# A change to a kernel

A Trainium2 kernel in raw Bass. Each change is traced through the code before it is run; then its result is given, and at the end why.

## The inputs

From the reference program:

~~~python
D_MODEL = 1024
BATCH = 1
SEQ = 512
DEPTH = 2
GRID_W = 64
CTX_LEN = 256
HEAD_DIM = 64
ROPE_THETA = 10000.0
EPS = 1e-6
Q_BLOCK = 128
A_Q_HEADS = 8
A_KV_HEADS = 2
A_WIDTH = A_Q_HEADS * HEAD_DIM
A_KV_WIDTH = A_KV_HEADS * HEAD_DIM
B_WIDTH = D_MODEL // 2
B_WINDOWS = (2, 4, 8, 16)
B_GROUPS = len(B_WINDOWS)
B_GROUP_W = B_WIDTH // B_GROUPS
EVEN_IN = A_WIDTH + 2 * A_KV_WIDTH + B_WIDTH
EVEN_MIX = A_WIDTH + B_WIDTH
C_Q_HEADS = 16
C_KV_HEADS = 4
C_WIDTH = C_Q_HEADS * HEAD_DIM
C_KV_WIDTH = C_KV_HEADS * HEAD_DIM
ODD_IN = C_WIDTH + 2 * C_KV_WIDTH
WINDOW = 128
N_SIDE = WINDOW // Q_BLOCK
BAND_BLOCKS = 2 * N_SIDE + 1
BAND_LEN = BAND_BLOCKS * Q_BLOCK
FFN_HIDDEN = int(math.ceil(8 * D_MODEL / 3 / 256)) * 256
N_EVEN = (DEPTH + 1) // 2
N_ODD = DEPTH // 2
NORM_EPS = 1e-6
A_HEADS = 8
A_NOPE = 64
A_ROPE = 32
A_KV_RANK = 128
A_V_DIM = 64
A_SCALE = (A_NOPE + A_ROPE) ** -0.5
IDX_HEADS = 8
IDX_DIM = 64
TOPK_MAX = 256
B_HEADS = 4
B_QK_DIM = 64
C_HEADS = 16
def setup_inputs(seed=0):
    out = dict(first_inputs(seed))
    for name, value in second_inputs(seed + 1).items():
        if name != "x":
            out[name + "_2"] = value
    return out
def setup_inputs(seed=0):
    import zlib
    import numpy as np
    out = dict(_drawn_inputs(seed))
    spreads = {}
    factors = {'g_pre_mix': 2.685,
     'we_q_gain': 8.0,
     'we_k_gain': 8.0,
     'wo_sink': 64.0,
     'norm_mix_2': 6.447,
     'norm_ffn_2': 6.014,
     'norm_final_2': 8.096,
     'ev_kv_gain_2': 8.0,
     'ev_lambda_2': 7.579,
     'ev_subln_2': 8.0,
     'od_cmp_pe_2': 4.639}
    for name, (base, spread) in spreads.items():
        noise = np.random.default_rng([zlib.crc32(name.encode()), seed]).standard_normal(out[name].shape)
        drawn = base * np.exp(spread * noise) if base else spread * noise
        out[name] = __import__('jax').numpy.asarray(drawn.astype(out[name].dtype))
    for name, factor in factors.items():
        out[name] = (out[name] * factor).astype(out[name].dtype)
    return out
~~~

## The kernel

This version passes the check below. Parts that the changes do not touch are left out, as marked.

~~~python
import math
from contextlib import ExitStack, contextmanager
import numpy as np
import concourse.bass as bass
from concourse import mybir
F32 = mybir.dt.float32
F32R = mybir.dt.float32r
BF16 = mybir.dt.bfloat16
ALU = mybir.AluOpType
ACT = mybir.ActivationFunctionType
AX = mybir.AxisListType
P = 128
D = 1024
DC = D // P
SEQ = 512
CTX = 256
TOK = SEQ + CTX
# ... lines 18 to 29 left out
X_ONLY = [(0, SEQ)]
# ... lines 31 to 39 left out
    def __init__(self, eng, sem):
        self.eng, self.sem, self.n, self.i, self.per, self.base = eng, sem, 0, None, 0, 0
# ... lines 42 to 47 left out
    def link(self, ins):
        self.eng.wait_ge(self.sem, self.mark(ins))
# ... lines 50 to 64 left out
        self.sems = {}
# ... lines 66 to 69 left out
        self.stages = []
# ... lines 71 to 76 left out
    def reserve(self, name, n):
        self.sem(name)
        if name not in self.counted:
            self.counted.append(name)
            self.total[name] = 1
        base = self.total[name]
        self.total[name] = base + n
        return base
# ... lines 85 to 89 left out
    def at(self, name, shape, dt, offset):
        return self.nc.alloc_sbuf_tensor_at(name, shape, dt, offset=self.base0 + offset)
def flat(ap):
    return ap.rearrange("p a b -> p (a b)")
class Stage:
    def __init__(self, kit):
        self.kit = kit
        self.prev = self.next = None
        kit.stages.append(self)
# ... lines 99 to 106 left out
    def gpsimd(self, pool, chain):
        pass
class Start(Stage):
    def __init__(self, kit):
        super().__init__(kit)
        kit.reserve("w_lo_ready", 2)
        kit.reserve("slab_mm", 2)
        kit.reserve("psum_free0", 1)
        kit.reserve("psum_free1", 1)
        kit.reserve("o_free", 2)
    def gpsimd(self, pool, chain):
        k = self.kit
        ahead = {"w_lo_ready": 2, "slab_mm": 2, "psum_free0": 1, "psum_free1": 1, "o_free": 2}
# ... lines 120 to 130 stand in the diff
            src = self.shift.rearrange("p j c -> p c j")
            for at in self.shift_at:
                ins = act.activation(self.hi[:, :, at:at + 2], src if n == 2 else src.to_broadcast([P, DC, 2]), ACT.Copy)
            chain.link(ins)
    def dve_shift(self, dve):
        if self.shift is not None:
            n = self.shift.shape[1]
            src = self.shift.rearrange("p j c -> p c j")
            dve.wait_ge(self.kit.sems["pre_hi"], self.b["pre_hi"] + 1)
# ... lines 140 to 143 left out
    def act_hi(self, act, c, m=None):
        k = self.kit
        at = slice(c, c + 1) if isinstance(c, int) else bass.ds(c, 1)
        for j, (t0, t1) in enumerate(self.groups):
            ins = act.activation(self.hi[:, at, self.columns(t0, t1)], k.x[:, at, t0:t1], ACT.Identity, bias=0.0, scale=self.cols[:, j, at])
        ins.then_inc(k.sems["pre_hi"], 1)
    def dve_lo(self, dve, c):
        k = self.kit
        at = slice(c, c + 1) if isinstance(c, int) else bass.ds(c, 1)
        dve.wait_ge(k.sems["pre_hi"], c + (self.b["pre_hi"] + 1))
        for j, (t0, t1) in enumerate(self.groups):
            ins = dve.scalar_tensor_tensor(self.lo[:, at, self.columns(t0, t1)], k.x[:, at, t0:t1], self.cols[:, j, at], self.hi[:, at, self.columns(t0, t1)].bitcast(F32), ALU.mult, ALU.subtract)
        ins.then_inc(k.sems["pre_lo"], 1)
    def act_factor(self, act, chain):
        k, T = self.kit, self.T
        act.wait_ge(k.sems["mean_ready"], self.b["mean_ready"] + 1)
        inverse_root(act, chain, k, k.n_r[:, :T], flat(k.ps[:, 4:6])[:, :T]).then_inc(k.sems["r_ready"], 1)
class Modulation(Stage):
    TILES = 16
    def __init__(self, kit, w, cols_in, x_in, consts_in, rest_in, masks):
        super().__init__(kit)
        self.w, self.cols_in, self.x_in, self.consts_in, self.rest_in, self.masks = w, cols_in, x_in, consts_in, rest_in, masks
        for name in ("cols_in", "x_in", "consts_in", "rest_in", "silu_0", "silu_c", "mod_mm", "mod_row", "mod_turn", "mod_done", "x_sq", "x_acc"):
            kit.sem(name)
        for c in range(DC):
            kit.sem(f"mod_in{c}")
        self.pre = Pre(kit, kit.scale_mix[:, 0], kit.shift_mix[:, 0], X_CTX, kit.h_hi, kit.h_lo)
# ... lines 171 to 187 left out
    def gpsimd(self, pool, chain):
        k = self.kit
        pool.memset(k.silu_c[:], 0.0).then_inc(k.sems["silu_0"], 1)
        self.next.first_low(pool)
        pool.wait_ge(k.sems["rest_in"], 16 * len(self.rest_in))
# ... lines 193 to 225 left out
                means(pe, k, 4, k.n_acc, TOK).then_inc(k.sems["mean_ready"], 1)
# ... lines 227 to 240 left out
        tiles = lambda t: t[:, 0:self.TILES, :].rearrange("p (j b) m -> p j b m", b=4)
# ... lines 242 to 262 left out
class ModRows:
    def __init__(self, kit, w, first, count, per, groups, parts, gated=False):
        self.kit, self.w, self.first, self.per, self.groups, self.parts = kit, w, first, per, groups, parts
# ... lines 266 to 275 left out
    def load(self, act, m, i, e):
        k, s = self.kit, e % 2 if self.double else 0
        act.wait_ge(k.sems["mrow_done"], self.b_done + (m if not self.double else max(m - 1, 0) if isinstance(m, int) else m - 1))
# ... lines 279 to 282 left out
    def sums(self, dve, m, i, e):
# ... lines 284 to 297 left out
        at = slice(self.first, self.first + self.turns * self.per)
# ... lines 299 to 301 left out
        for l, name, groups in self.parts:
            modulated(k, dve, l, name, groups)
def spread_columns(pe, k, out, cols, g, width):
    n = P // g
    for i in range(width // P):
        for e in range(g):
            ins = pe.matmul(out[e * n:(e + 1) * n, i * P:(i + 1) * P], cols[:, i * g + e:i * g + e + 1].to_broadcast([P, n]), k.ident[:], start=True, stop=True)
    return ins
# ... lines 310 to 313 left out
def means(pe, k, bank, squares, T, start=True, stop=True):
    for g, (t0, t1) in enumerate(((0, SEQ), (SEQ, T))[:1 + (T > SEQ)]):
        ins = pe.matmul(k.ps[:, bank + g, 0:t1 - t0], k.ones[:], squares[:, t0:t1], start=start, stop=stop, skip_group_check=True)
    return ins
# ... lines 318 to 326 stand in the diff
        k, n = self.kit, self.T // P
        act.wait_ge(k.sems["y_mean"], self.b["y_mean"] + 1)
        act.activation(k.hn_col[:, 0:n], k.ps[:, 5, 0:n], ACT.Sqrt, bias=k.eps[:, 0:1]).then_inc(k.sems["y_std"], 1)
    def y_factor(self, dve):
        k, n = self.kit, self.T // P
        dve.wait_ge(k.sems["y_std"], self.b["y_std"] + 1)
        dve.reciprocal(k.hn_rcol[:, 0:n], k.hn_col[:, 0:n]).then_inc(k.sems["y_rcol"], 1)
    def y_spread(self, pe):
        k, n = self.kit, self.T // P
# ... lines 336 to 367 stand in the diff
        r = flat(k.ps[:, 6:8])
        self.y_factor(dve)
        dve.wait_ge(k.sems["y_rstd"], b["y_rstd"] + 1)
        for c in range(DC):
            for j, (t0, t1) in enumerate(self.groups):
                ins = dve.scalar_tensor_tensor(k.n_t[:, c % 2, t0:t1], k.y[:, c, t0:t1], self.cols[:, j, c:c + 1], r[:, t0:t1], ALU.mult, ALU.mult)
            ins.then_inc(k.sems["gate_t"], 1)
            if c == 1:
                self.pre.dve_shift(dve)
            if c >= 1:
# ... lines 378 to 386 stand in the diff
        self.src, self.cols, self.dst, self.T = src, cols, dst, SEQ
        kit.stages[-2].feed(self)
        self.b = {n: kit.reserve(n, 1) for n in ("y_mean", "y_std", "y_rcol", "y_rstd")}
# ... lines 390 to 393 left out
    def vector(self, dve, chain):
        k, b, T = self.kit, self.b, self.T
        r = flat(k.ps[:, 6:8])
        self.y_factor(dve)
        dve.wait_ge(k.sems["y_rstd"], b["y_rstd"] + 1)
        for c in range(DC):
            dve.scalar_tensor_tensor(self.dst[:, c], self.src[:, c, 0:T], self.cols[:, 0, c:c + 1], r[:, 0:T], ALU.mult, ALU.mult)
class Linear(Stage):
    def __init__(self, kit, w, hi, lo, groups, mode, dst=None, segs=None, side=None, rows=None, norm=None, post=None, tiles=None, close=False, latent=()):
# ... lines 403 to 409 stand in the diff
        self.M, self.KT, self.T = w.shape[0], w.shape[2] // P, groups[-1][1]
        self.shifted = norm is not None and norm.shift is not None
        self.halves = self.shifted and self.T == SEQ
        self.groups = [(0, SEQ // 2), (SEQ // 2, SEQ + 2)] if self.halves else ([(0, SEQ), (SEQ + 2, TOK + 4)] if norm.twice else [(0, SEQ), (SEQ, TOK + 2)]) if self.shifted else groups
        self.segs = segs or [(0, self.M, 1.0)]
        M = self.M
# ... lines 416 to 431 left out
        self.beside = beside
# ... lines 433 to 438 left out
    def columns(self, m):
        return [(0, SEQ // 2), (SEQ // 2, SEQ + 2)] if m in self.latent else self.groups
    def shift_sums(self, s):
# ... lines 442 to 451 stand in the diff
    def slot(self, e):
        return (self.n0 + e) % 2
    def slabs(self, eng, body, m0=0, m1=None):
# ... lines 455 to 471 left out
    def sync(self, sp):
        k = self.kit
        def load(m, i, e):
            s = self.slot(e)
            sp.wait_ge(k.sems["w_lo_ready"], m + (self.b_lo - 1))
            sp.dma_start(k.w_raw[:, s, 0:self.KT * P], (self.w[bass.ds(m, 1)] if not isinstance(m, int) else self.w[m:m + 1]).rearrange("o p n -> p (o n)")).then_inc(k.sems[f"raw_in{s}"], 16)
        self.slabs(sp, load)
    def high(self, act, m, i, e):
        k, s = self.kit, self.slot(e)
        act.wait_ge(k.sems[f"raw_in{s}"], self.turn(i, e) * 16 + 16)
        act.wait_ge(k.sems["slab_mm"], m + (self.b_mm - 1))
        act.activation(k.w_hi[:, s, 0:self.KT * P], k.w_raw[:, s, 0:self.KT * P], ACT.Copy).then_inc(k.sems["w_hi_ready"], 1)
# ... lines 484 to 486 left out
    def empty(self, eng, scale, m, e, last=False):
        k, s, T = self.kit, self.slot(e), self.T
        eng.wait_ge(k.sems["slab_mm"], m + (self.b_mm + 1))
        dst, src = self.tile(m), self.main(s).unsqueeze(1)
        tokens = self.tokens
        if self.norm:
# ... lines 493 to 496 left out
            if self.shifted:
                eng.tensor_scalar(k.b_col[:, e % 2, :], self.shift_sums(s), scale, None, ALU.mult).then_inc(k.sems["evicted"], 1)
            ins = eng.scalar_tensor_tensor(two(dst[:, 0, :]) if tokens is not self.tokens else dst, src, scale, r, ALU.mult, ALU.mult)
            if self.shifted:
                ins.then_inc(k.sems["evicted"], 1)
                eng.wait_ge(k.sems["evicted"], m * 2 + (self.b_ev + 2))
                eng.sem_inc(k.sems[f"psum_free{s}"], 1)
# ... lines 504 to 507 left out
            elif self.beside:
                ins.then_inc(k.sems["tile_out"], 1)
                eng.wait_ge(k.sems["tile_out"], m + (self.b_out + 1))
                eng.sem_inc(k.sems[f"psum_free{s}"], 1)
# ... lines 512 to 521 left out
            ins.then_inc(k.sems[f"psum_free{s}"], 1)
            return
        ins.then_inc(k.sems["tile_out"], 1)
        eng.wait_ge(k.sems["tile_out"], m + (self.b_out + 1))
# ... lines 526 to 536 stand in the diff
            self.first_high(act)
        if rows and self.mode != "gated":
            rows.load(act, 0, 0, 0)
# ... lines 540 to 542 left out
        elif self.feeds:
# ... lines 544 to 551 left out
                if rows:
                    rows.load(act, m + 2, i + 1, e + 2)
            self.slabs(act, body, 0, self.M - 2)
# ... lines 555 to 560 stand in the diff
                if isinstance(self.to, Gate) and e == 0:
                    self.to.next.high(act, 0, 0, 0)
            if self.post:
# ... lines 564 to 579 left out
    def gate(self, act, chain):
        k = self.kit
        pairs, T = self.M // 2, self.T
# ... lines 583 to 604 left out
    def low(self, pool, m, i, e):
        k, s = self.kit, self.slot(e)
        pool.wait_ge(k.sems["w_hi_ready"], m + (self.b_hi + 1))
        ins = pool.tensor_tensor(k.w_lo[:, s, 0:self.KT * P], k.w_raw[:, s, 0:self.KT * P], k.w_hi[:, s, 0:self.KT * P].bitcast(F32), ALU.subtract)
        ins.then_inc(k.sems["w_lo_ready"], 1)
    def first_low(self, pool):
        self.low(pool, 0, 0, 0)
        self.low(pool, 1, 0, 1)
    def gpsimd(self, pool, chain):
# ... lines 614 to 620 left out
        if self.beside:
            for m in range(self.M, self.M + 2):
                self.beside.gpsimd(pool, m)
# ... lines 624 to 630 stand in the diff
            if not isinstance(step, tuple):
                step()
                continue
# ... lines 634 to 648 left out
    def tensor(self, pe):
        k = self.kit
        self.products(pe)
        if self.to:
            pe.wait_ge(k.sems["sq_used"], self.b_sum + self.M - 1)
# ... lines 654 to 656 left out
            pe.wait_ge(k.sems["sq_ready"], self.b_sq + self.M)
            column_means(pe, k, k.f_sq[:, (self.M - 1) % 2], self.T, start=False).then_inc(k.sems["y_mean"], 1)
    def products(self, pe):
        k = self.kit
        def tile(m, i, e, parts=None, wait=lambda part, c: None):
# ... lines 662 to 665 left out
            for g, (t0, t1) in enumerate(self.columns(m) if self.latent else self.groups):
                low = g > 0
                for n, (part, c) in enumerate(parts):
                    w, h = ((k.w_hi, self.hi), (k.w_hi, self.lo), (k.w_lo, self.hi))[part]
                    if part == 2 and not low:
                        pe.wait_ge(k.sems["w_lo_ready"], m + (self.b_lo + 1))
                        low = True
# ... lines 673 to 682 left out
        a, K = self.prev, self.KT
        if isinstance(a, Split):
            def wait(part, c):
                if c in a.chunks and part == 0:
                    pe.wait_ge(k.sems["split_hi"], a.b + a.chunks.index(c) + 1)
                if c in a.chunks and part == 1:
                    pe.wait_ge(k.sems["split_lo"], a.b_lo + a.chunks.index(c) + 1)
            order = [c for c in range(K) if c not in a.chunks] + a.chunks
            tile(0, 0, 0, [(part, c) for part in (0, 2, 1) for c in order], wait)
            self.slabs(pe, tile, 1)
            return
        hi_in = lambda c: (lambda: pe.wait_ge(k.sems["pre_hi"], self.norm.b["pre_hi"] + c + 1))
# ... lines 695 to 704 stand in the diff
            return
        if a and a.post:
            def sums():
                pe.wait_ge(k.sems["sq_used"], a.b_sum + a.M)
                means(pe, k, 4, k.n_acc, self.T).then_inc(k.sems["mean_ready"], 1)
            first, last = range(K // 2), range(K // 2, K)
            order = [x for c in first for x in (hi_in(c), (0, 0, c), (0, 2, c), lo_in(c), (0, 1, c))]
# ... lines 712 to 717 left out
        if a and a.mode == "gated":
            made = lambda n: (lambda: pe.wait_ge(k.sems["act_ready"], a.b_act + n))
            order = [made(K - 1)] + [(0, part, c) for part in range(3) for c in range(K - 1)]
# ... lines 721 to 726 left out
    def vector(self, dve, chain):
        k, T = self.kit, self.T
        if self.norm:
            dve.wait_ge(k.sems["r_ready"], self.norm.b["r_ready"] + 1)
        if self.mode == "gated":
            r = self.like(k.n_r)
            gate, up = self.slot(0), self.slot(1)
            tokens = self.tokens if self.shifted else [(0, T)]
            with chain.loop(self.M // 2, 4 + (2 if self.shifted else 0)) as p:
# ... lines 736 to 739 left out
                dve.sem_inc(k.sems[f"psum_free{gate}"], 1)
# ... lines 741 to 758 left out
                dve.tensor_tensor(k.act_lo[:, at, :T], k.f_t[:, :T].unsqueeze(1), k.act_hi[:, at, :T].bitcast(F32), ALU.subtract).then_inc(k.sems["act_ready"], 1)
# ... lines 760 to 762 left out
                self.rows.finish(dve, chain)
            return
        if self.side:
# ... lines 766 to 771 stand in the diff
                self.empty(dve, scale, m, e)
                if self.rows:
                    self.rows.sums(dve, m, i, e)
# ... lines 775 to 789 left out
class Rope(Stage):
    def __init__(self, kit, t, m0, m1, rot, table, hi=None, lo=None, lo0=0, T=SEQ):
        super().__init__(kit)
        self.t, self.m0, self.n, self.rot, self.table = t, m0, m1 - m0, rot, table
        self.hi, self.lo, self.lo0, self.T = hi, lo, lo0, T
# ... lines 795 to 799 left out
    def turns(self, eng, body, chain=None, per=0):
# ... lines 801 to 807 left out
    def at(self, m, first=None):
        first = self.m0 if first is None else first
        return bass.ds(m + first, 1) if not isinstance(m, int) else slice(first + m, first + m + 1)
    def before(self, eng, name, base, m, lag):
        if not isinstance(m, int) or m >= lag:
            eng.wait_ge(self.kit.sems[name], m + (base + 1 - lag))
# ... lines 814 to 819 left out
    def gpsimd(self, pool, chain):
        k = self.kit
        def body(m, e):
            self.before(pool, "rot_sum", self.b_a, m, 2)
            pool.tensor_tensor(k.rot_c[:, e % 2, :].unsqueeze(1), self.t[:, self.at(m), 0:SEQ], self.table[:, 0, :].unsqueeze(1), ALU.mult).then_inc(k.sems["rot_cos"], 1)
        self.turns(pool, body)
    def scalar(self, act, chain):
        k, T = self.kit, self.T
# ... lines 828 to 836 left out
    def vector(self, dve, chain):
        k, T = self.kit, self.T
        def low(m, e):
            dve.wait_ge(k.sems["rot_hi"], m + (self.b_h + 1))
            dve.tensor_tensor(self.lo[:, self.at(m, self.lo0), 0:T], k.rot_q[:, e % 2, 0:T].unsqueeze(1), self.hi[:, self.at(m), 0:T].bitcast(F32),
                              ALU.subtract).then_inc(k.sems["rot_done"], 1)
# ... lines 843 to 869 left out
class RopeBeside:
    BANKS = (4, 5, 6)
    def __init__(self, kit, linear, rot, table, rot_c, tiles):
        self.kit, self.linear, self.rot, self.table, self.rot_c = kit, linear, rot, table, rot_c
        self.tiles = tiles
        linear.attach(self)
        self.b = {name: kit.reserve(name, len(tiles)) for name in ("rot_mm", "rot_cos", "rot_sum", "rot_done")}
        self.b["rot_hi"] = kit.reserve("rot_hi", sum("lo" in tile for tile in tiles))
    def at(self, s):
        for n, tile in enumerate(self.tiles):
            if tile["slab"] == s:
                return n
        return None
# ... lines 883 to 885 left out
        return sum("lo" in tile for tile in self.tiles[:n + 1])
    def bank(self, n):
# ... lines 888 to 900 left out
    def gpsimd(self, pool, m):
        n = self.at(m - 2)
        if n is None:
            return
        self.is_out(pool, m - 2)
        if n >= 2:
            pool.wait_ge(*self.count("rot_sum", n - 1))
        pool.tensor_tensor(self.rot_c[:, n % 2, :], self.src(n), self.tiles[n].get("table", self.table)[:, 0, :], ALU.mult).then_inc(self.kit.sems["rot_cos"], 1)
# ... lines 909 to 913 left out
            if "lo" in tile:
                dve.wait_ge(*self.count("rot_hi", self.split_no(n)))
                if tile["hi"].shape[-1] > SEQ:
                    dve.tensor_tensor(tile["lo"][:, SEQ:], self.linear.tile(m - 2)[:, 0, SEQ:], tile["hi"][:, SEQ:].bitcast(F32), ALU.subtract)
                dve.tensor_tensor(tile["lo"][:, 0:SEQ], self.bank(n), tile["hi"][:, 0:SEQ].bitcast(F32), ALU.subtract).then_inc(S["rot_done"], 1)
# ... lines 919 to 927 left out
            dve.tensor_tensor(self.bank(n) if "lo" in tile else self.src(n), self.bank(n), self.rot_c[:, n % 2, :], ALU.add).then_inc(S["rot_sum"], 1)
    def scalar(self, act, chain, m):
        n = self.at(m - 3)
        if n is None or "lo" not in self.tiles[n]:
# ... lines 932 to 936 left out
        if tile["hi"].shape[-1] > SEQ:
            act.activation(tile["hi"][:, SEQ:], self.linear.tile(m - 3)[:, 0, SEQ:], ACT.Copy)
        act.activation(tile["hi"][:, 0:SEQ], self.bank(n), ACT.Copy).then_inc(self.kit.sems["rot_hi"], 1)
class WindowBeside(RopeBeside):
    BATCHES = [(0, 0, 4), (0, 4, 6), (1, 0, 4), (1, 4, 6)]
    def __init__(self, kit, linear, rot, table, rot_c, tiles, first_v, v_tok):
        super().__init__(kit, linear, rot, table, rot_c, tiles)
        self.first_v, self.v_tok = first_v, v_tok
        self.b_turned, self.b_tok = kit.reserve("v_turned", 4), kit.reserve("v_tok_in", 4)
# ... lines 946 to 951 left out
        for n, (j, t0, t1) in enumerate(self.BATCHES):
# ... lines 953 to 964 left out
        for n, (j, t0, t1) in enumerate(self.BATCHES):
# ... lines 966 to 968 left out
class CompressBeside(RopeBeside):
    GATES, MAIN, SMALL = slice(0, 192), slice(192, 320), slice(320, 384)
    def __init__(self, kit, linear, rot, table, rot_c, tiles, w1, w1_in, first_v, toks):
        super().__init__(kit, linear, rot, table, rot_c, tiles)
        self.w1, self.w1_in, self.first_v, self.toks = w1, w1_in, first_v, toks
        self.b_dbl = kit.dma_count("doubled", 8)
        self.b2 = {name: kit.reserve(name, n) for name, n in (
            ("gate_sig", 1), ("gate_turned", 1), ("gates_in", 1), ("comp_mm", 2), ("comp_pe", 2), ("comp_gel", 2), ("comp_out_mm", 2), ("comp_out", 2),
            ("v_turned", 4), ("v_tok_in", 4))}
# ... lines 978 to 1033 left out
    def scalar(self, act, chain, m):
# ... lines 1035 to 1049 left out
        if m in (10, 11):
# ... lines 1051 to 1054 left out
            act.activation(k.gel[:, :, 0:CMP_N], self.bank7(self.MAIN).rearrange("p (g n) -> p g n", n=32)[:, :, 0:CMP_N], ACT.Gelu_apprx_tanh,
                           bias=k.pe_term[:, kind:kind + 1]).then_inc(S["comp_gel"], 1)
# ... lines 1057 to 1098 left out
    def tile(self, m):
        return self.linear.tile(m)[:, 0, :]
# ... lines 1101 to 1180 left out
    def gpsimd(self, pool, m):
        if m == 2:
            pool.wait_ge(self.kit.sems["side_in"], self.loaded)
        super().gpsimd(pool, m)
# ... lines 1185 to 1244 left out
class Transposes(Stage):
    def __init__(self, kit, batches):
        super().__init__(kit)
        self.batches = batches
        self.b_t = kit.reserve("tp_ready", len(batches))
        self.b_f = kit.reserve("tp_free", len(batches))
        self.b_h = kit.reserve("tp_hi", sum(1 for b in batches if b[3]))
    def bank(self, n):
        return 2 + n % 4
    def tensor(self, pe):
        k = self.kit
        for n, (blocks, parts, _, _) in enumerate(self.batches):
            if n >= 4:
                pe.wait_ge(k.sems["tp_free"], self.b_f + n - 3)
            for src, col in blocks:
                rows, cols = src.shape[0], src.shape[1]
# ... lines 1261 to 1264 left out
        for n, (_, parts, _, high) in enumerate(self.batches):
# ... lines 1266 to 1270 left out
        for n, (_, parts, out, high) in enumerate(self.batches):
# ... lines 1272 to 1278 left out
    def __init__(self, kit, J, batches, scores, tiles, slots, pv, prepare, marks, finish, pt, spread=False, sink=None, unroll=False, queries=None):
# ... lines 1280 to 1286 left out
        self.tiles, self.slots, self.pv, self.prepare, self.marks, self.finish = tiles, slots, pv, prepare, marks, finish
# ... lines 1288 to 1298 left out
    def turns(self, eng, body, chain=None, per=0):
# ... lines 1300 to 1310 left out
    def steps(self, eng, unit, batch, chain=None, per=0):
# ... lines 1312 to 1481 left out
class PairAttend(Stage):
    def __init__(self, kit, J, scores, pv, prepare, finish, pt, one=False, spread=False, adds=None):
# ... lines 1484 to 1498 left out
        at = 8 * (p // QT % 2) + 2 * (p % QT)
# ... lines 1500 to 1503 left out
    def bank(self, p, a):
# ... lines 1505 to 1591 left out
    def gpsimd(self, pool, chain):
        if not self.adds:
            return
        for b in range(self.B):
            pool.wait_ge(*self.count("part_ready", b + 1))
            self.adds(pool, b).then_inc(self.kit.sems["part_used"], 1)
class PadKeys(Stage):
    def __init__(self, kit, jobs):
        super().__init__(kit)
        self.jobs = jobs
    def scalar(self, act, chain):
        for dst, hi, lo in self.jobs:
# ... lines 1604 to 1606 left out
        for dst, hi, lo in self.jobs:
            for a, b in ((0, 0), (1, 1), (0, 1)):
                dve.tensor_copy(dst[64 * b:64 * b + 64, a, 1, :], lo[64 * a:64 * a + 64])
    def gpsimd(self, pool, chain):
        for dst, hi, lo in self.jobs:
            for part, src in enumerate((hi, lo)):
                pool.tensor_copy(dst[0:64, 1, part, :], src[64:128])
class Load(Stage):
    def __init__(self, kit, loads, wait=True):
        super().__init__(kit)
        self.wait = wait
        self.loads = loads
        self.b = kit.side_in
        kit.side_in += 16 * len(loads)
        kit.sem("side_in")
# ... lines 1622 to 1627 left out
    def __init__(self, kit, steps):
        super().__init__(kit)
        self.steps = steps
# ... lines 1631 to 1633 left out
    def __init__(self, kit, tiles, n, T):
        super().__init__(kit)
        self.tiles, self.n, self.T, self.g = tiles, n, T, P // n
        self.block = kit.block2[:, 0:P:HD] if n == HD else kit.ones[:, 0:1]
        c = len(tiles)
        self.b = {s: kit.reserve(s, m) for s, m in (("hn_sq", c), ("hn_sum", c), ("hn_std", 1), ("hn_rstd", 1), ("hn_spread", c), ("hn_done", c))}
    def col(self, i, q):
        at = (i * (self.T // P) + q) * self.g
        return slice(at, at + self.g)
    def scalar(self, act, chain):
        k, S, T = self.kit, self.kit.sems, self.T
# ... lines 1645 to 1652 left out
        k, S, T = self.kit, self.kit.sems, self.T
# ... lines 1654 to 1666 left out
        k, S, T = self.kit, self.kit.sems, self.T
# ... lines 1668 to 1674 left out
    def __init__(self, kit, jobs):
        super().__init__(kit)
        self.jobs = jobs
        self.b_m = kit.reserve("job_mm", len(jobs))
        self.b_f = kit.reserve("job_free", len(jobs))
        self.b_h = kit.reserve("job_hi", sum(1 for j in jobs if j[2]))
    def tensor(self, pe):
        k, S = self.kit, self.kit.sems
        for n, (mms, out, high) in enumerate(self.jobs):
# ... lines 1684 to 1690 left out
        for n, (_, out, high) in enumerate(self.jobs):
# ... lines 1692 to 1696 left out
        for n, (_, out, high) in enumerate(self.jobs):
# ... lines 1698 to 1728 left out
class CmpAttend(Stage):
    def __init__(self, kit, q0):
        super().__init__(kit)
        self.q0 = q0
        self.b = {s: kit.reserve(s, 8) for s in ("cs_mm", "cs_sub", "cs_exp", "cs_p", "cs_tr", "cs_pa", "cs_pb", "cs_pv", "cs_out")}
# ... lines 1734 to 1771 left out
    def vector(self, dve, chain):
# ... lines 1773 to 1775 left out
        def shift(n):
# ... lines 1777 to 1781 left out
        def normalise(n):
# ... lines 1783 to 1785 left out
            first = self.head(n, 0) * 3
# ... lines 1787 to 1803 left out
    def scalar(self, act, chain):
# ... lines 1805 to 1811 left out
        for n in range(8):
# ... lines 1813 to 1815 left out
            act.activation(k.c_pt[0:32, 2 * (n % 2) + 1, :], k.ps[0:32, 5, :], ACT.Copy).then_inc(S["cs_pb"], 1)
class Split(Stage):
    def __init__(self, kit, tiles, in_place=False, chunks=()):
        super().__init__(kit)
        self.chunks = list(chunks)
        self.tiles, self.in_place = tiles, in_place
        self.b = kit.reserve("split_hi", len(tiles))
        self.b_lo = kit.reserve("split_lo", len(tiles))
    def scalar(self, act, chain):
        k, S = self.kit, self.kit.sems
        for n, (src, hi, lo) in enumerate(self.tiles):
# ... lines 1827 to 1833 left out
            act.activation(hi, src, ACT.Copy).then_inc(S["split_hi"], 1)
    def gpsimd(self, pool, chain):
        if self.next:
            self.next.first_low(pool)
    def vector(self, dve, chain):
        k, S = self.kit, self.kit.sems
        for n, (src, hi, lo) in enumerate(self.tiles):
# ... lines 1841 to 1843 left out
    def __init__(self, kit, out, src):
        super().__init__(kit)
        self.out, self.src = out, src
        kit.sem("stored")
# ... lines 1848 to 1851 left out
    def __init__(self, kit, act_part):
        super().__init__(kit)
        self.act_part = act_part
    def scalar(self, act, chain):
        self.act_part(act, chain)
def memory(kit):
    H, A, Y, TMP, W, C = 24576, 73984, 123136, 147712, 160000, 184576
    k, at = kit, kit.at
# ... lines 1860 to 1862 left out
    k.ha = (at("ha_hi", [P, DC, SEQ], F32R, H), at("ha_lo", [P, DC, SEQ], F32R, H + 16384))
    k.hb = (at("hb_hi", [P, DC, SEQ], F32R, H + 32768), at("hb_lo", [P, DC, SEQ], F32R, Y))
    k.n_r = at("n_r", [P, TOK], F32, TMP + 9216)
# ... lines 1866 to 1871 stand in the diff
    k.f_sq = at("f_sq", [P, 2, TOK], F32, TMP)
    k.n_acc = at("n_acc", [P, TOK], F32, TMP + 6144)
    k.w_raw = at("w_raw", [P, 2, KMAX * P], F32, W)
# ... lines 1875 to 1879 left out
    k.n_sq = at("n_sq", [P, 2, TOK], F32, A)
# ... lines 1881 to 1899 left out
    k.mean = at("mean", [P, 4, TOK], F32, A + 46080)
# ... lines 1901 to 1923 left out
    def small(name, shape, dt=F32):
        size = int(np.prod(shape[1:])) * (2 if dt == BF16 else 4)
        t = at(name, shape, dt, c[0])
        c[0] += -(-size // 32) * 32
        return t
    k.c_x = at("c_x", [P, D], F32, C + 8 * SEQ)
    k.table = small("table", [P, 2, 2, SEQ])
    k.ident, k.ones, k.rot_a, k.rot_b, k.block2 = (small(n, [P, P]) for n in ("ident", "ones", "rot_a", "rot_b", "block2"))
    k.masks = small("masks", [P, 6, P], BF16)
    k.masks_f = at("masks_f", [P, 6, P], F32, TMP)
    k.ident_b, k.causal, k.band_l, k.band_r = (k.masks[:, n, :] for n in range(4))
    k.cmp_mask = flat(k.masks[:, 4:6, :]).rearrange("p (q n) -> p q n", n=64)
# ... lines 1936 to 1941 stand in the diff
    k.scale_mix, k.scale_ffn, k.gate_mix, k.gate_ffn, k.shift_mix, k.shift_ffn = (
        small(n, [P, 2, 2, DC]) for n in ("scale_mix", "scale_ffn", "gate_mix", "gate_ffn", "shift_mix", "shift_ffn"))
    k.gains2 = small("gains2", [P, 5, 1, DC])
# ... lines 1945 to 1979 left out
def split_out(k, h, chunk, cols, scale=None):
    T, (h_hi, h_lo) = cols, h
    s = scale if scale is not None else 1.0
    def high(act, psum):
        return act.activation(h_hi[:, chunk, T[0]:T[1]], psum, ACT.Copy, scale=s)
    def low(dve, psum):
        hi = h_hi[:, chunk, T[0]:T[1]].bitcast(F32)
        if scale is None:
            return dve.tensor_tensor(h_lo[:, chunk, T[0]:T[1]], psum, hi, ALU.subtract)
        return dve.scalar_tensor_tensor(h_lo[:, chunk, T[0]:T[1]], psum, scale, hi, ALU.mult, ALU.subtract)
    return high, low
def plan(k, d):
    ds = lambda j, at=0, n=1: slice(at + j, at + j + n) if isinstance(j, int) else bass.ds(j + at, n)
# ... lines 1993 to 2002 left out
    first = Modulation(k, d["w_mod"], [(k.c_cols[:], d["c_cols"])], [(k.x[:, :, 0:SEQ], d["x"]), (k.x[:, :, SEQ:TOK], d["ctx"])], consts, rest, (k.masks[:], k.masks_f[:]))
    def rows(first, count, per, groups, parts, gated=False):
        return ModRows(k, d["w_mod_rows"], first, count, per, groups, parts, gated)
    def ffn(l, groups, h, norm, beside={}, post=None):
# ... lines 2007 to 2015 left out
    def queries(hi, lo, tile, lo_tile, col0=0, width=256):
# ... lines 2017 to 2021 left out
        for c, t0, width in regions:
# ... lines 2023 to 2075 left out
    def pool_job(g):
# ... lines 2077 to 2079 left out
        high, low = split_out(k, (k.h_hi, k.h_lo), 4 + g, (0, TOK), k.pool_scale[:, g:g + 1])
# ... lines 2081 to 2100 left out
        tiles, regions, masks = window_tiles(qi), [], []
# ... lines 2102 to 2152 left out
    def latent_out(dve, o, b):
        first = 4 + 4 * turns2[b // 2][0] + 2 * turns2[b // 2][1]
# ... lines 2155 to 2183 left out
    pre = Pre(k, k.gains2[:, 2], None, X_ONLY, *k.hb)
    Linear(k, d["ev_out"], *k.ha, X_ONLY, "add", k.x, post=pre)
    odd = Pre(k, k.gains2[:, 1], None, X_ONLY, *k.ha)
    ffn(2, X_ONLY, k.hb, pre, post=odd)
# ... lines 2188 to 2198 left out
        hi, lo = keys_at[2 * kind + grp]
        return paired_scores(pe, s, qi, k.q_hi[:, 4 * grp + j, :], k.lo_3[:, 4 * grp + j, :], k.qkv2_hi[:, hi, :], k.lo_3[:, lo, :])
    def gated(dve, chain, rinv, probs, turn, qi):
        kind, grp, j = turns3[turn]
        first = (8 * grp + j) * 3 + kind + 1
# ... lines 2204 to 2223 left out
    pre = Pre(k, k.gains2[:, 3], None, X_ONLY, *k.hb)
# ... lines 2225 to 2228 left out
def uv_job(k, c, w_in):
# ... lines 2230 to 2234 left out
    high, low = split_out(k, k.ha, c, (0, SEQ))
# ... lines 2236 to 2240 left out
        k.ps = ctx.enter_context(nc.psum_tensor("ps", [P, 8, 512], F32))
# ... lines 2242 to 2281 left out
def slabs(w, cols=None, rows=None):
# ... lines 2283 to 2323 left out
        for t0, t1 in ((0, SEQ), (SEQ, TOK)):
# ... lines 2325 to 2363 left out
    at = np.cumsum([0, 512, 256, 128, 32, 512, 64, 8, 512, 512, 512])
# ... lines 2365 to 2401 left out
~~~

## The check

Each version is built for the chip and then run in the instruction-level simulator with its race detector on. The run must end, and the outputs must be finite and agree with the reference within bounds. A version can fail by a data race, a semaphore race, a deadlock, NaN or inf, wrong values, a read of memory that it has not written, or a refusal by the build. The simulator fills memory that was never written with NaN and refuses most reads of bytes that still belong to an earlier tile.

## Change 1, to the kernel above

~~~diff
--- before.py
+++ after.py
@@ -120,11 +120,11 @@
         for name in k.counted:
             pool.sem_inc(k.sems[name], 1 + ahead.get(name, 0))
 class Pre:
-    def __init__(self, kit, cols, shift, groups, hi, lo, twice=False):
+    def __init__(self, kit, cols, shift, groups, hi, lo, twice=False, mean=True):
         self.kit, self.cols, self.shift, self.groups, self.hi, self.lo, self.twice = kit, cols, shift, groups, hi, lo, twice
         self.T = groups[-1][1]
         self.shift_at = (SEQ, TOK + 2) if twice else (self.T,)
-        self.b = {n: kit.reserve(n, c) for n, c in (("pre_hi", DC), ("pre_lo", DC), ("mean_ready", 1), ("r_ready", 1))}
+        self.b = {n: kit.reserve(n, c) for n, c in (("pre_hi", DC), ("pre_lo", DC), ("mean_ready", int(mean)), ("r_ready", 1))}
     def act_shift(self, act, chain):
         if self.shift is not None:
             n = self.shift.shape[1]
@@ -318,9 +318,9 @@
 def inverse_root(act, chain, k, out, mean):
     chain.link(act.activation(out, mean, ACT.Ln, bias=k.eps[:, 0:1]))
     return act.activation(out, out, ACT.Exp, scale=-0.5)
-def column_means(pe, k, squares, T, start=True, stop=True):
+def column_means(pe, k, squares, T, start=True, stop=True, bank=5, at=0):
     for q in range(T // P):
-        ins = pe.matmul(k.ps[:, 5, q:q + 1], squares[:, q * P:(q + 1) * P], k.ones[:, 0:1], start=start and q == 0, stop=stop, skip_group_check=True)
+        ins = pe.matmul(k.ps[:, bank, at + q:at + q + 1], squares[:, q * P:(q + 1) * P], k.ones[:, 0:1], start=start and q == 0, stop=stop, skip_group_check=True)
     return ins
 class RootColumns:
     def y_root(self, act):
@@ -336,32 +336,82 @@
         pe.wait_ge(k.sems["y_rcol"], self.b["y_rcol"] + 1)
         spread_columns(pe, k, flat(k.ps[:, 6:8]), k.hn_rcol[:, 0:n], 1, self.T).then_inc(k.sems["y_rstd"], 1)
 class Gate(Stage, RootColumns):
+    SELF, CROSS = 0, 8
     def __init__(self, kit, groups, cols, norm_cols, shift, hi, lo, twice=False):
         super().__init__(kit)
-        self.groups, self.cols, self.T = groups, cols, groups[-1][1]
+        self.groups, self.cols, self.T, self.n = groups, cols, groups[-1][1], groups[-1][1] // P
+        self.ahead = kit.stages[-2].rows is None
         kit.stages[-2].feed(self)
-        self.b = {n: kit.reserve(n, c) for n, c in (("y_mean", 1), ("y_std", 1), ("y_rcol", 1), ("y_rstd", 1), ("gate_t", DC), ("gate_x", DC), ("sq_ready", DC), ("sq_used", DC - 1))}
-        self.pre = Pre(kit, norm_cols, shift, groups, hi, lo, twice)
+        self.b = {n: kit.reserve(n, c) for n, c in (("y_mean", 1), ("y_std", 1), ("y_rcol", 1), ("y_rstd", 1), ("gate_t", DC), ("gate_x", DC),
+                                                    ("s_mean", 1), ("x_mean", 1), ("x_std", 1), ("x_rcol", 1), ("x_rstd", 1))}
+        if not self.ahead:
+            self.b.update({n: kit.reserve(n, c) for n, c in (("x_sq_ready", DC), ("x_sq_used", DC - 1))})
+        self.pre = Pre(kit, norm_cols, shift, groups, hi, lo, twice, mean=False)
     def tensor(self, pe):
+        k, T, a = self.kit, self.T, self.kit.stages[self.kit.stages.index(self) - 1]
+        if not self.ahead:
+            self.y_spread(pe)
+            return
+        column_means(pe, k, k.s1_acc, T, bank=4, at=self.SELF)
         self.y_spread(pe)
+        pe.wait_ge(k.sems["s1_ready"], a.b_s1 + a.M)
+        column_means(pe, k, k.s1_sq[:, (a.M - 1) % 2], T, start=False, bank=4, at=self.SELF)
+        column_means(pe, k, k.s2_acc, T, start=False, bank=4, at=self.CROSS)
+        pe.wait_ge(k.sems["s_op"], a.b_s + 3 * (a.M - 1) + 1)
+        column_means(pe, k, k.s2_p, T, start=False, bank=4, at=self.CROSS).then_inc(k.sems["s_mean"], 1)
     def pe_squares(self, pe, c):
         k = self.kit
-        pe.wait_ge(k.sems["sq_ready"], self.b["sq_ready"] + c + 1)
-        means(pe, k, 4, k.n_sq[:, c % 2], self.T, c == 0, c == DC - 1).then_inc(k.sems["sq_used"] if c < DC - 1 else k.sems["mean_ready"], 1)
+        pe.wait_ge(k.sems["x_sq_ready"], self.b["x_sq_ready"] + c + 1)
+        column_means(pe, k, k.n_sq[:, c % 2], self.T, start=(c == 0), bank=4, at=self.SELF).then_inc(k.sems["x_sq_used"] if c < DC - 1 else k.sems["s_mean"], 1)
+    def x_spread(self, pe):
+        k = self.kit
+        pe.wait_ge(k.sems["x_rcol"], self.b["x_rcol"] + 1)
+        spread_columns(pe, k, flat(k.ps[:, 4:6]), k.hn_rcol[:, 8:8 + self.n], 1, self.T).then_inc(k.sems["x_rstd"], 1)
+    def x_square(self, dve, chain):
+        k, n = self.kit, self.n
+        r, s, sums = k.hn_rcol[:, 0:n], k.s_col[:, 0:n], lambda at: k.ps[:, 4, at:at + n]
+        dve.wait_ge(k.sems["s_mean"], self.b["s_mean"] + 1)
+        if not self.ahead:
+            dve.tensor_copy(s, sums(self.SELF)).then_inc(k.sems["x_mean"], 1)
+            return
+        t = k.hn_col[:, 16:16 + n]
+        chain.link(dve.tensor_tensor(t, sums(self.SELF), r, ALU.mult))
+        chain.link(dve.tensor_tensor(t, t, sums(self.CROSS), ALU.add))
+        chain.link(dve.tensor_tensor(t, t, r, ALU.mult))
+        chain.link(dve.tensor_tensor(s, s, t, ALU.add))
+        dve.tensor_scalar(s, s, 0.0, None, ALU.max).then_inc(k.sems["x_mean"], 1)
+    def x_root(self, act):
+        k, n = self.kit, self.n
+        act.wait_ge(k.sems["x_mean"], self.b["x_mean"] + 1)
+        act.activation(k.hn_col[:, 8:8 + n], k.s_col[:, 0:n], ACT.Sqrt, bias=k.eps[:, 0:1]).then_inc(k.sems["x_std"], 1)
+    def x_reciprocal(self, dve):
+        k, n = self.kit, self.n
+        dve.wait_ge(k.sems["x_std"], self.b["x_std"] + 1)
+        dve.reciprocal(k.hn_rcol[:, 8:8 + n], k.hn_col[:, 8:8 + n]).then_inc(k.sems["x_rcol"], 1)
+    def x_factor(self, act):
+        k, T = self.kit, self.T
+        act.wait_ge(k.sems["x_rstd"], self.b["x_rstd"] + 1)
+        act.activation(k.n_r[:, :T], flat(k.ps[:, 4:6])[:, :T], ACT.Copy).then_inc(k.sems["r_ready"], 1)
     def scalar(self, act, chain):
         k, T, b = self.kit, self.T, self.b
         self.y_root(act)
-        self.next.high(act, 1, 0, 1)
         self.pre.act_shift(act, chain)
         for c in range(DC):
             act.wait_ge(k.sems["gate_x"], b["gate_x"] + c + 1)
-            if c < DC - 1:
+            if self.ahead or c < DC - 1:
                 self.pre.act_hi(act, c)
-            if c >= 2:
-                act.wait_ge(k.sems["sq_used"], b["sq_used"] + c - 1)
-            act.activation(k.n_sq[:, c % 2, :T], k.x[:, c, :T], ACT.Square, scale=D ** -0.5).then_inc(k.sems["sq_ready"], 1)
-        self.pre.act_hi(act, DC - 1)
-        self.pre.act_factor(act, chain)
+            if not self.ahead:
+                if c >= 2:
+                    act.wait_ge(k.sems["x_sq_used"], b["x_sq_used"] + c - 1)
+                act.activation(k.n_sq[:, c % 2, :T], k.x[:, c, :T], ACT.Square, scale=D ** -0.5).then_inc(k.sems["x_sq_ready"], 1)
+            if self.ahead and c == 2:
+                self.x_root(act)
+            if self.ahead and c == 5:
+                self.x_factor(act)
+        if not self.ahead:
+            self.pre.act_hi(act, DC - 1)
+            self.x_root(act)
+            self.x_factor(act)
         self.next.high(act, 2, 0, 2)
     def vector(self, dve, chain):
         k, T, b = self.kit, self.T, self.b
@@ -378,9 +428,14 @@
                 self.pre.dve_lo(dve, c - 1)
             dve.wait_ge(k.sems["gate_t"], b["gate_t"] + c + 1)
             dve.tensor_tensor(k.x[:, c, :T], k.x[:, c, :T], k.n_t[:, c % 2, :T], ALU.add).then_inc(k.sems["gate_x"], 1)
+            if self.ahead and c == 1:
+                self.x_square(dve, chain)
+            if self.ahead and c == 3:
+                self.x_reciprocal(dve)
         self.pre.dve_lo(dve, DC - 1)
-    def gpsimd(self, pool, chain):
-        self.next.low(pool, 1, 0, 1)
+        if not self.ahead:
+            self.x_square(dve, chain)
+            self.x_reciprocal(dve)
 class Norm(Stage, RootColumns):
     def __init__(self, kit, src, cols, dst):
         super().__init__(kit)
@@ -403,7 +458,7 @@
         super().__init__(kit)
         self.rows, self.norm, self.post = rows, norm, post
         self.step = 1 if close else 2
-        self.order, self.beside, self.latent, self.to = tiles, None, latent, None
+        self.order, self.beside, self.latent, self.to, self.extra = tiles, None, latent, None, False
         self.side, self.feeds = side, False
         self.w, self.hi, self.lo, self.mode, self.dst = w, hi, lo, mode, dst
         self.tokens = groups
@@ -442,10 +497,18 @@
         return self.kit.ps[:, 2 * s + 1, SEQ // 2:SEQ // 2 + 2]
     def feed(self, to=None):
         self.feeds, self.to = True, to
+        self.extra = isinstance(to, Gate) and to.ahead
+        if self.extra:
+            self.b_s, self.b_s1 = self.kit.reserve("s_op", 3 * self.M - 2), self.kit.reserve("s1_ready", self.M)
         self.b_out, self.b_sq, self.b_sum = (self.kit.reserve(n, self.M - int(n == "sq_used" and to is not None)) for n in ("tile_out", "sq_ready", "sq_used"))
     def square(self, act, m, e):
         k, T = self.kit, self.T
         act.activation(k.f_sq[:, e % 2, :T].unsqueeze(1), self.tile(m), ACT.Square, scale=D ** -0.5).then_inc(k.sems["sq_ready"], 1)
+        if self.extra:
+            at = slice(m, m + 1) if isinstance(m, int) else bass.ds(m, 1)
+            for j, (t0, t1) in enumerate(self.to.groups):
+                ins = act.activation(k.s1_sq[:, e % 2, t0:t1].unsqueeze(1), self.tile(m)[:, :, t0:t1], ACT.Square, scale=k.gate_d[:, j, at])
+            ins.then_inc(k.sems["s1_ready"], 1)
     def tile(self, m):
         m = self.order[m] if self.order else m
         return self.dst[:, bass.ds(m, 1) if not isinstance(m, int) else slice(m, m + 1), :self.T]
@@ -526,11 +589,24 @@
         eng.sem_inc(k.sems[f"psum_free{s}"], 1)
         if self.post:
             self.post.dve_lo(eng, m)
+        if self.extra:
+            for j, (t0, t1) in enumerate(self.to.groups):
+                at = slice(m, m + 1) if isinstance(m, int) else bass.ds(m, 1)
+                ins = eng.scalar_tensor_tensor(k.s2_p[:, t0:t1].unsqueeze(1), self.tile(m)[:, :, t0:t1], k.gate_2d[:, j, at], k.x[:, at, t0:t1], ALU.mult, ALU.mult)
+            ins.then_inc(k.sems["s_op"], 1)
         if last and self.to:
             return
+        if self.extra:
+            eng.wait_ge(k.sems["s_op"], m * 3 + (self.b_s + 1))
+            eng.tensor_tensor(k.s2_acc[:, :T], k.s2_acc[:, :T], k.s2_p[:, :T], ALU.add).then_inc(k.sems["s_op"], 1)
+            eng.wait_ge(k.sems["s_op"], m * 3 + (self.b_s + 2))
         eng.wait_ge(k.sems["sq_ready"], m + (self.b_sq + 1))
         eng.tensor_tensor(k.n_acc[:, :T], k.n_acc[:, :T], k.f_sq[:, e % 2, :T], ALU.add).then_inc(k.sems["sq_used"], 1)
         eng.wait_ge(k.sems["sq_used"], m + (self.b_sum + 1))
+        if self.extra:
+            eng.wait_ge(k.sems["s1_ready"], m + (self.b_s1 + 1))
+            eng.tensor_tensor(k.s1_acc[:, :T], k.s1_acc[:, :T], k.s1_sq[:, e % 2, :T], ALU.add).then_inc(k.sems["s_op"], 1)
+            eng.wait_ge(k.sems["s_op"], m * 3 + (self.b_s + 3))
     def scalar(self, act, chain):
         k, rows = self.kit, self.rows
         if not self.prev:
@@ -555,6 +631,8 @@
             if self.to:
                 act.preload_act_table_set("sqrt_and_others")
             for e in range(2):
+                if isinstance(self.to, Gate) and e == 1:
+                    self.to.next.high(act, 1, 0, 1)
                 split(self.M - 2 + e, self.M - 2 + e)
                 if self.next:
                     self.next.high(act, e, 0, e)
@@ -624,7 +702,7 @@
         if self.next:
             self.next.first_low(pool)
         if isinstance(self.to, Gate):
-            self.to.next.low(pool, 0, 0, 0)
+            self.to.next.first_low(pool)
     def two(self, pe, order):
         k, left, begun, low = self.kit, [sum(1 for x in order if isinstance(x, tuple) and x[0] == e) for e in range(2)], set(), set()
         for step in order:
@@ -695,10 +773,17 @@
         lo_in = lambda c: (lambda: pe.wait_ge(k.sems["pre_lo"], self.norm.b["pre_lo"] + c + 1))
         if isinstance(a, (Modulation, Gate)):
             order = []
+            squares = lambda c: (lambda: a.pe_squares(pe, c))
+            gate = isinstance(a, Gate)
             for c in range(K):
+                first = gate and not a.ahead and c == K - 1
+                if first:
+                    order.append(squares(c))
                 order += [hi_in(c), (0, 0, c), (0, 2, c), (1, 0, c), (1, 2, c)]
-                if isinstance(a, Gate):
-                    order.append(lambda c=c: a.pe_squares(pe, c))
+                if gate and not a.ahead and not first:
+                    order.append(squares(c))
+                if gate and c == (4 if a.ahead else K - 1):
+                    order.append(lambda: a.x_spread(pe))
                 order += [lo_in(c), (0, 1, c), (1, 1, c)]
             self.two(pe, order)
             self.slabs(pe, tile, 2)
@@ -766,6 +851,11 @@
             self.side(dve, chain, self.empty)
             return
         if self.feeds:
+            if self.extra:
+                dve.memset(k.s1_acc[:, :T], 0.0)
+                dve.memset(k.s2_acc[:, :T], 0.0)
+                dve.tensor_scalar(k.gate_d[:], self.to.cols, D ** -0.5, None, ALU.mult)
+                chain.link(dve.tensor_scalar(k.gate_2d[:], self.to.cols, 2.0 / D, None, ALU.mult))
             chain.link(dve.memset(k.n_acc[:, :T], 0.0))
         for m0, m1, scale in self.segs:
             def body(m, i, e, scale=scale):
@@ -1866,6 +1956,10 @@
     k.mod_sb = at("mod_sb", [P, SEQ], F32, Y + 6144)
     k.act_hi = at("act_hi", [P, KMAX, TOK], F32R, A)
     k.act_lo = at("act_lo", [P, KMAX, TOK], F32R, A + 24576)
+    k.s1_sq = at("s1_sq", [P, 2, TOK], F32, A + 18432)
+    k.s2_p = at("s2_p", [P, TOK], F32, A + 43008)
+    k.s1_acc = at("s1_acc", [P, TOK], F32, A + 46080)
+    k.s2_acc = at("s2_acc", [P, TOK], F32, TMP + 9216)
     k.y = at("y", [P, DC, TOK], F32, Y)
     k.f_s = at("f_s", [P, TOK], F32, TMP)
     k.f_t = at("f_t", [P, TOK], F32, TMP + 3072)
@@ -1936,6 +2030,8 @@
     k.cmp_valid = small("cmp_valid", [P, QT])
     k.hn_col, k.hn_rcol = small("hn_col", [P, 64]), small("hn_rcol", [P, 64])
     k.eps = small("eps", [P, 1])
+    k.s_col = small("s_col", [P, TOK // P])
+    k.gate_d, k.gate_2d = small("gate_d", [P, 2, DC]), small("gate_2d", [P, 2, DC])
     k.modv = small("modv", [P, 2 * 6 * DC, 2])
     k.b_both = small("b_both", [P, 2 * 6 * DC, 2])
     k.gains = small("gains", [P, 4, 2 * DC])
~~~

### Trace

1. The hunks in order.
 - `Pre` takes `mean`, so a Gate reserves zero of `mean_ready`.
 - `column_means` takes `bank` and `at`.
 - `Gate` gets `ahead`, semaphores `s_mean`, `x_mean`, `x_std`, `x_rcol`, `x_rstd`, `x_sq_ready`, `x_sq_used`, and bank 4 columns 0 and 8. `n_r` now comes from `x_factor`.
 - `Gate.vector` calls `x_square` and `x_reciprocal`; `Gate.gpsimd` is removed.
 - `Linear` gets `extra`, `s_op` and `s1_ready`, with second squares in `square` and cross products in `empty`.
 - Slab 1's `high` moves into `Linear.scalar`; slab 1's `low` moves into `first_low`.
 - `products` places `pe_squares` and `x_spread`.
 - `Linear.vector` clears accumulators and fills `gate_d`, `gate_2d`.
 - `memory` places `s1_sq`, `s2_p`, `s1_acc`, `s2_acc`, `s_col`, `gate_d`, `gate_2d`.

2. Algebra. The new x is x + y·g·r. Its mean square is s + r·(2/D)Σxyg + r²·(1/D)Σ(yg)². `gate_d` is g·D^-0.5 inside a Square, giving (yg)²/D; `gate_2d` is 2g/D. `x_square` forms (self·r + cross)·r + s. That is the same value, clamped at 0 before the root with eps.

3. Does PE read `s1_acc` too early? `column_means(pe, k, k.s1_acc, ...)` opens `Gate.tensor` with no wait. Just before it, `Linear.tensor` waits `sq_used` at b_sum+M-1, which comes before the `s1_acc` add of m=M-2, so that wait is not enough. The next wait, `sq_ready` at b_sq+M, follows ACT's square of tile M-1. That square reads a tile DVE announces in `empty(M-1)`, and DVE enters that only after `eng.wait_ge(k.sems["s_op"], m * 3 + (self.b_s + 3))` for m=M-2. The add has landed by then, with `s2_acc`'s earlier one. The ACT wait on `tile_out` is in a left-out line, but its square already had to have it.

4. `s_op` counts. m=0 gives b_s+1, +2, +3; a middle m=3 gives +10, +11, +12; the last tile gives only 3(M-1)+1 = 3M-2, the number reserved. PE's wait is `b_s + 3 * (a.M - 1) + 1`, and `s1_ready` is M against M. Apart from the one that `Start` has the pool give every counted semaphore, all increments of `s_op` are DVE's.

5. Is a buffer rewritten early? `s1_sq[e % 2]` for m is written once tile m is out, which follows the completed add of m-1, hence of m-2. `s2_p` for m+1 follows the wait on b_s+3m+2. The memsets precede a linked `n_acc` memset on the same strict-FIFO engine. ACT's first use of `gate_d` comes after a later DVE increment.

6. Bank 4 bits, ahead case. Only the first matmul, q=0 at column 0, has start. As the Trainium skill's PSUM page says, that clears the bits over the bank and the written quadrants, so columns 1..5 and 8..13 overwrite at first touch and add afterwards. SELF gets `s1_acc` plus the last `s1_sq`; CROSS gets `s2_acc` plus the last `s2_p`. In the non-ahead case start is c==0 and q==0, and chunks 1..7 add. Both are sound.

7. Bank conflicts. `y_root` reads bank 5 while PE writes bank 4. DVE reads bank 4 after `s_mean`; PE next writes it in `x_spread`, after `x_rcol`, itself after `x_std` and `x_mean`. ACT's read of banks 4 and 5 follows `x_rstd`. The gate multiply reads banks 6 and 7; slabs use 0 to 3. Each DVE operation has at most one PSUM input.

8. Deadlock, ahead. DVE c=0, c=1, then `x_square`, needing PE's `s_mean`, which follows `y_spread` and the Linear's last products. ACT at c=2 does `act_hi(2)`, then `x_root`. DVE at c=3 does `dve_lo(2)`, needing pre_hi 3, already given, then `x_reciprocal`. PE at c=4 passes `hi_in(4)` (ACT c=4) and spreads; its earlier `lo_in(3)` comes from DVE at c=4. ACT at c=5 reads it, having got gate_x 6 from DVE c=5, whose `dve_lo(4)` needs pre_hi 5. No cycle.

9. Deadlock, other case. ACT at c=7 squares before `act_hi(7)`; PE takes `squares(7)` before `hi_in(7)`, giving `s_mean`. DVE finishes `dve_lo(7)`, copies and signals; ACT roots; DVE inverts; PE spreads after the hi products of 7; ACT copies. `x_sq_used` reaches 7 of 7, and the deepest wait is c=7: b+6.

10. Moved slab 1. `high(act, 1, 0, 1)` at e=1 waits `slab_mm` at 1 + b_mm - 1, all earlier slabs done. Does slab M-1 depend on ACT's pending split of M-1? It needs the bank freed by `empty(M-3)` and its own weights, made earlier; no. Its raw load waits for `low(M-1)` on the pool, which precedes `first_low`. The removed `Gate.gpsimd` left just that one `low`, so each slab still gets exactly one, in order.

11. Overlaps. With 3072 bytes a chunk, `s1_sq` covers `act_hi` chunks 6 and 7; `s2_p` and `s1_acc` cover `act_lo` chunks 6 and 7. W to C is 24576 bytes, so KMAX looks to be 8, and 2816 hidden units are 22 chunks: 8+8+6 would leave the last pass chunks 0..5. The lines of `ffn` are left out, so the split is not confirmed. `s2_acc` shares bytes with `n_r`, whose gated DVE readers are before the memset; the next write, `x_factor`, is after PE's read through `s_mean`.

12. Who writes `s_col` first? An ahead Gate reads it; a Gate whose Linear has `rows` copies it. The order lies in left-out lines of `plan`; a mix output carrying `rows` before each ffn output would settle it. The update keeps it current, since x changes only in Gates there.

13. Operands. `scale=k.gate_d[:, j, at]` is [P,1], as in `act_hi`. `hn_col` slots 0, 8, 16 hold 6 each, disjoint. `r` from `y_factor` is complete, because `y_rstd` follows `y_rcol`. The small tiles add 160 bytes.

14. Weighing. No fault is met in the printed lines. The riskiest new access is PE's unwaited read of `s1_acc`, closed by the `sq_ready` wait together with the `s_op` wait at +3. What remains open is the unseen ffn split, the order of Gates and other users of region A. The forecast is a pass.

Verdict before the run: it passes the check (chance of passing: 77 in 100).

### Result

The version read memory that it had not written, or went out of bounds.

~~~text
RuntimeError: Attempt to read data for sbuf tensor gate_mix_143 (id: 100) accessed memory that's partially uninitialized
~~~

## Trying a fix

The message says that an instruction reads `gate_mix_143` (id 100) where part of what it reads was never written. `gate_mix` is [P, 2, 2, DC]: layer, token group, chunk. A Gate's own multiply takes `self.cols[:, j, c:c + 1]` only for the j of `enumerate(self.groups)`. The change adds `dve.tensor_scalar(k.gate_d[:], self.to.cols, ...)` and its `gate_2d` twin in `Linear.vector`. Each reads 2 * DC = 16 columns, both groups. `modulated(k, dve, l, name, groups)` gets the groups to fill, so a layer run on `X_ONLY` likely has only the 8 columns of j = 0. The first of the two lines sets the fault off. A repair can read only the groups that the Gate has. Cutting both scalings to `len(self.to.groups)` does that; filling unused columns would satisfy the read check too, but keep a read that nothing needs. The other readers, in `square` and `empty`, already follow `self.to.groups`.

~~~diff
--- before.py
+++ after.py
@@ -855,6 +855,7 @@
                 dve.memset(k.s1_acc[:, :T], 0.0)
                 dve.memset(k.s2_acc[:, :T], 0.0)
-                dve.tensor_scalar(k.gate_d[:], self.to.cols, D ** -0.5, None, ALU.mult)
-                chain.link(dve.tensor_scalar(k.gate_2d[:], self.to.cols, 2.0 / D, None, ALU.mult))
+                n = len(self.to.groups)
+                dve.tensor_scalar(k.gate_d[:, 0:n], self.to.cols[:, 0:n], D ** -0.5, None, ALU.mult)
+                chain.link(dve.tensor_scalar(k.gate_2d[:, 0:n], self.to.cols[:, 0:n], 2.0 / D, None, ALU.mult))
             chain.link(dve.memset(k.n_acc[:, :T], 0.0))
         for m0, m1, scale in self.segs:
~~~

With one group the two scalings read columns j = 0 alone, which the Gate's multiply needs anyway; with two groups they read what they read before. Every later read of `gate_d` and `gate_2d` uses a j below that length. No semaphore count, link or tile size changes. What remains is a fault that this stop hid: the order of the Gates behind `s_col`, or another user of region A. A pass is likely. Chance of passing: 84 in 100.

The patched version passed the check.

The run confirms that the two whole-slice reads were the fault and that no further one was hidden behind them in this check; the patched version was not run on a chip. The patch cures the fault, adds no order and gives up no part of the change. Which layer and which columns were unwritten stays likely, as the try said, since `plan` and `modulated` are largely left out. No other printed line needs the same mend.

## Why change 1 failed

The rule that decides the case comes from the check: an instruction such as this `tensor_scalar` may not read unwritten bytes, even if nothing uses the result. Before the change, the Gate's `self.cols[:, j, c:c + 1]` protected these columns, because its loop over `self.groups` names one group at a time. By the code, a chip would compute unused garbage there: only the checker objects (not run on a chip).

The trace in hindsight. No step asked who writes the source of the two `tensor_scalar` lines. Step 1 noted only that they fill `gate_d` and `gate_2d`; step 5 asked only when ACT uses the result; step 13 checked the `[P,1]` scale and the 160 bytes. Step 12 did ask for the first writer, but only of `s_col`. It was assumed that all of `self.to.cols` is filled.

The printed code casts doubt on that: `X_ONLY` has a single group, while `gate_mix` always has room for two.

Step 14 went wrong in its weighing: it took PE's read of `s1_acc` for the riskiest new access, and its list of what remained open left out who fills the columns that the two `tensor_scalar` lines read. The counts in steps 4, 9 and 13 hold on recounting.

To carry over. When a change precomputes a scaled copy of a whole table whose earlier readers index it per group, check that every group column is written for every user, or limit the copy to that user's group count.
